# A change to a kernel

A Trainium2 kernel in Tile. Each change is traced through the code before it is run; then its result is given, and at the end why.

## The inputs

From the reference program:

~~~python
D_MODEL = 1024
BATCH = 1
SEQ = 1024
DEPTH = 1
N_META = 16
EPS = 1e-6
D_FF = 2816
CHUNK = 64
A_DK = 128
A_DV = 128
A_HEADS = D_MODEL // A_DV
A_CONV = 4
A_WK = A_HEADS * A_DK
A_WV = A_HEADS * A_DV
B_N = 64
B_HEADS = D_MODEL // B_N
B_W = B_HEADS * B_N
W_LORA = 64
AA_LORA = 64
G_LORA = 160
B_GN_EPS = B_N * 1e-5
B_COLS = 3 * B_W + W_LORA + AA_LORA + G_LORA
IN_SIZES = (A_WK, A_WK, A_WV, A_WV, A_HEADS, A_HEADS, B_COLS, D_MODEL, D_MODEL)
IN_TOTAL = sum(IN_SIZES)
kernel_name = "meta_macaron_deltanet_rwkv7_hybrid"
_drawn_inputs = setup_inputs
def setup_inputs(seed: int = 0) -> dict:
    key = jax.random.key(seed)
    ks = jax.random.split(key, 32)
    f32 = jnp.float32
    def nrm(k, shape, scale):
        return jax.random.normal(k, shape, f32) * scale
    def gain(k, shape):
        return 1.0 + 0.02 * jax.random.normal(k, shape, f32)
    dt = jnp.exp(jax.random.uniform(ks[8], (DEPTH, A_HEADS), f32, np.log(1e-3), np.log(1e-1)))
    return {
        "x": nrm(ks[0], (BATCH, SEQ, D_MODEL), 1.0),
        "meta_tokens": nrm(ks[1], (N_META, D_MODEL), 1.0),
        "ffn1_norm": gain(ks[2], (DEPTH, D_MODEL)),
        "ffn1_w_gu": nrm(ks[3], (DEPTH, D_MODEL, 2 * D_FF), D_MODEL ** -0.5),
        "ffn1_w_down": nrm(ks[4], (DEPTH, D_FF, D_MODEL), D_FF ** -0.5),
        "mix_norm": gain(ks[5], (DEPTH, D_MODEL)),
        "w_in": nrm(ks[6], (DEPTH, D_MODEL, IN_TOTAL), D_MODEL ** -0.5),
        "a_conv_w": nrm(ks[7], (DEPTH, A_CONV, 2 * A_WK + A_WV), A_CONV ** -0.5),
        "a_log_rate": jnp.log(jax.random.uniform(ks[9], (DEPTH, A_HEADS), f32, 1.0, 16.0)),
        "a_dt_bias": dt + jnp.log(-jnp.expm1(-dt)),
        "a_out_norm": gain(ks[10], (DEPTH, A_DV)),
        "b_shift_mu": jax.random.uniform(ks[11], (DEPTH, B_COLS), f32, 0.0, 1.0),
        "b_w0": jax.random.uniform(ks[12], (DEPTH, B_W), f32, -6.5, -1.5),
        "b_w_up": nrm(ks[13], (DEPTH, W_LORA, B_W), 0.5 * W_LORA ** -0.5),
        "b_a0": nrm(ks[14], (DEPTH, B_W), 0.1),
        "b_a_up": nrm(ks[15], (DEPTH, AA_LORA, B_W), AA_LORA ** -0.5),
        "b_g_up": nrm(ks[16], (DEPTH, G_LORA, B_W), G_LORA ** -0.5),
        "b_k_k": 0.85 + 0.05 * jax.random.normal(ks[17], (DEPTH, B_W), f32),
        "b_k_a": 1.0 + 0.05 * jax.random.normal(ks[18], (DEPTH, B_W), f32),
        "b_r_k": nrm(ks[19], (DEPTH, B_HEADS, B_N), 0.1),
        "b_ln_gain": gain(ks[20], (DEPTH, B_W)),
        "b_ln_bias": nrm(ks[21], (DEPTH, B_W), 0.02),
        "w_out": nrm(ks[22], (DEPTH, D_MODEL, D_MODEL), D_MODEL ** -0.5),
        "ffn2_norm": gain(ks[23], (DEPTH, D_MODEL)),
        "ffn2_w_gu": nrm(ks[24], (DEPTH, D_MODEL, 2 * D_FF), D_MODEL ** -0.5),
        "ffn2_w_down": nrm(ks[25], (DEPTH, D_FF, D_MODEL), D_FF ** -0.5),
        "final_norm": gain(ks[26], (D_MODEL,)),
    }
def setup_inputs(seed=0):
    import zlib
    import numpy as np
    out = dict(_drawn_inputs(seed))
    spreads = {}
    factors = {'ffn1_norm': 5.68,
     'mix_norm': 3.77,
     'a_out_norm': 30.28,
     'b_w_up': 8.0,
     'b_a0': 6.094,
     'b_k_k': 151.496,
     'b_k_a': 4.226,
     'b_ln_gain': 200.0,
     'b_ln_bias': 200.0,
     'ffn2_norm': 23.717,
     'final_norm': 22.074}
    for name, (base, spread) in spreads.items():
        noise = np.random.default_rng([zlib.crc32(name.encode()), seed]).standard_normal(out[name].shape)
        drawn = base * np.exp(spread * noise) if base else spread * noise
        out[name] = __import__('jax').numpy.asarray(drawn.astype(out[name].dtype))
    for name, factor in factors.items():
        out[name] = (out[name] * factor).astype(out[name].dtype)
    return out
~~~

## The kernel

This version passes the check below. Parts that the changes do not touch are left out, as marked.

~~~python
import math
from contextlib import ExitStack
import numpy as np
import concourse.bass as bass
import concourse.tile as tile
from concourse import mybir
F32 = mybir.dt.float32
F32R = mybir.dt.float32r
AF = mybir.ActivationFunctionType
ALU = mybir.AluOpType
P = 128
D = 1024
KD = D // P
NMETA = 16
SEQ = 1024
T = NMETA + SEQ
DFF = 2816
NF = DFF // P
GROUPS = [6, 6, 5, 5]
SEGS = [(0, 528, 16), (528, 512, 0)]
FULL = 512
CB = 64
NCB = FULL // CB
CA = 128
NCA = FULL // CA
NPAIR = NCB // 2
NBLK = 4 * (2 * NPAIR + NCA)
CDEC = math.exp(-0.5)
EPS = 1e-6
NJ = 8
WB = 2
AHEAD = 1
S1 = 3
HK = KD // 2
HF = NF // 2
NTMP = 8
PK = {}
# ... lines 38 to 43 left out
NPK = _c
CK = {}
# ... lines 46 to 50 left out
NCK = _c
NSB = CK["rsA"][0]
def shape_constants():
    c = np.zeros((P, NCK), np.float32)
    def put(name, a):
        o, w = CK[name]
        c[: a.shape[0], o : o + w] = a
    r = np.arange(P)
    put("ones", np.ones((P, P)))
    put("ident", np.eye(P))
    blk = (r[:, None] // 64 == r[None, :] // 64).astype(np.float32)
    put("bd", blk)
    put("cmat", np.eye(P) - blk / 64.0)
    i = r[:, None] % 64
    t = np.arange(64)[None, :]
    put("mB", np.concatenate([(i < t), (i <= t)], 1).astype(np.float32))
    put("mA", np.where(r[:, None] <= r[None, :], 0.0, -1e30))
    im = np.arange(64)[:, None] % 32
    put("mBm", (im < np.arange(16)[None, :]).astype(np.float32))
    rs = np.ones(528)
    rs[0] = 0
    rs[16::64] = 0
    put("rsB", np.tile(rs, (P, 1)))
# ... lines 74 to 76 left out
    put("rsA", np.tile(rs, (P, 1)))
# ... lines 78 to 85 left out
def build(tc, nc, a):
    ctx = ExitStack()
    with ctx:
        g = K()
        g.tc, g.nc, g.a = tc, nc, a
        nc.scalar.preload_act_table_set("natural_log_exp_and_others")
        const = ctx.enter_context(tc.tile_pool(name="const", bufs=1))
        wp = ctx.enter_context(tc.tile_pool(name="wp", bufs=2))
        dram = ctx.enter_context(tc.tile_pool(name="dram", bufs=1, space=bass.MemoryType.DRAM))
        g.mmctx = ctx.enter_context(ExitStack())
        main_banks(g, 2, 3, 8)
        g.const, g.wp, g.dram = const, wp, dram
        g.ck = const.tile([P, NSB], F32, name="ck")
        nc.gpsimd.dma_start(g.ck[:, :P], a["ck"][:, :P])
        g.pk = const.tile([P, NPK], F32, name="pk")
        nc.gpsimd.dma_start(g.pk, a["pk"])
        def pv(n):
            o, w = PK[n]
            return g.pk[:, o : o + w]
        nc.vector.tensor_scalar(pv("omu"), pv("mu"), -1.0, 1.0, op0=ALU.mult, op1=ALU.add)
        nc.vector.tensor_scalar(pv("oka"), pv("ka"), -1.0, 1.0, op0=ALU.mult, op1=ALU.add)
        for n in ("w0", "a0"):
            nc.vector.tensor_scalar(pv(n), pv(n), -1.0, None, op0=ALU.mult)
        g.C = lambda n: g.ck[:, CK[n][0] : CK[n][0] + CK[n][1]]
        g.V = lambda n, i=0: g.pk[:, PK[n][0] + i : PK[n][0] + i + 1]
        hdr = [dram.tile([KD, P, sn], F32, name=f"hdr{s}") for s, (_, sn, _) in enumerate(SEGS)]
        mdr = [dram.tile([NJ, P, FULL], F32, name=f"mdr{s}") for s in range(2)]
        g.hdr, g.mdr = hdr, mdr
        g.sdr = dram.tile([NJ, 2, P, P], F32, name="sdr")
        g.gdr = [dram.tile([NJ, FULL], F32, name=f"gdr{s}") for s in range(2)]
        g.rdr = dram.tile([P, FULL], F32, name="rdr")
        g.h2dr = dram.tile([KD, P, FULL], F32, name="h2dr")
        g.h3dr = dram.tile([KD, P, FULL], F32, name="h3dr")
        g.hid = dram.tile([NF, P, T], F32, name="hid")
        g.worder, g.wready, g.wfetched, g.wused = list(weight_order()), [], 0, 0
        ffn1(g)
        middle(g)
        ffn2(g)
def split(g, src, hi, lo):
    g.nc.scalar.activation(hi, src, AF.Copy)
    g.nc.vector.tensor_tensor(lo, src, hi.bitcast(F32), op=ALU.subtract)
LORA = (56, 57, 58)
USES = {"segment": LORA, "new_b": (48, 40, 32), "new_a": (8, 0, 16), "gates": (24, 59, 67)}
def schedule():
    last = 2 * NJ - 1
    yield "segment", 0
    for act in ("new_b", "new_a", "operands", "inverses"):
        yield act, 0
    for it in range(last + 1):
        if it == NJ - 1:
# ... lines 136 to 140 left out
        for act in order.split():
            if act == "segment":
                yield act, 1
            elif act[-1] == "+":
                yield act[:-1], it + 1
            else:
                yield act, it
REGULAR = "merge_blocks new_b+ new_a+ chains operands+ inverses+ gates finish"
SWITCH = "gates segment new_b+ new_a+ merge_blocks operands+ chains finish inverses+"
FINAL = "gates merge_blocks chains fill finish"
def weight_order():
    def down_order(n):
        f = 0
        for G in GROUPS:
            for _ in range(2 if f + G == NF else 1):
                for m in range(KD):
                    yield f"wdn{n}", (m, slice(None), slice(f, f + G)), G
            f += G
    def tiles(cts, j=0):
        for ct in cts:
            yield "win", (ct + j % NJ,), KD
    yield from down_order(1)
    for act, it in schedule():
        yield from tiles(USES.get(act, ()), 0 if act == "segment" else it)
    for _ in range(2):
        for m in range(KD):
            yield "wout", (m,), KD
    yield from down_order(2)
def fetchw(g):
    name, idx, kk = g.worder[g.wfetched]
    g.wfetched += 1
    raw = g.wp.tile([P, KD, P], F32, name="wraw", tag="wraw", bufs=2)
    g.nc.sync.dma_start(raw[:, :kk, :], g.a[name][idx])
    w = g.wp.tile([P, 2, KD, P], F32R, name="w", tag="w", bufs=WB)
    split(g, raw[:, :kk, :], w[:, 0, :kk, :], w[:, 1, :kk, :])
    g.wready.append((name, idx, w))
def loadw(g, name, *idx):
    while g.wfetched < min(g.wused + 1 + AHEAD, len(g.worder)):
        fetchw(g)
    g.wused += 1
    n, i, w = g.wready.pop(0)
    assert (n, i) == (name, idx)
    return w
def main_banks(g, w, n, banks=6):
    g.mmctx.close()
    g.mmw = w
    pool = lambda name, bufs: g.mmctx.enter_context(
        g.tc.tile_pool(name=name, bufs=bufs, space=bass.MemoryType.PSUM, reuse_waits="tile"))
    g.mm = pool("mm", n)
    g.mx = pool("mx", banks - n * w)
def mm_tile(g, name, n=512):
    t = g.mm.tile([P, 512 * g.mmw], F32, name=name, tag="mm")
    o = 512 - n // 2 if n > 512 else 0
    return t[:, o : o + n]
def mm3(g, ps, w, kk, rhs):
    n = 3 * kk
    i = 0
    for k in range(kk):
        hi, lo = rhs(k)
        for l, r in ((w[:, 0, k, :], hi), (w[:, 0, k, :], lo), (w[:, 1, k, :], hi)):
            g.nc.tensor.matmul(ps, lhsT=l, rhs=r, start=i == 0, stop=i == n - 1)
            i += 1
class Rms:
    def __init__(self, g, sq, n, add_on=None):
        self.g, self.sq, self.n, self.acc, self.k = g, sq, n, None, 0
        self.eng = add_on or g.nc.vector
    def square(self, src):
        t = self.sq()
        self.g.nc.scalar.activation(t[:, : self.n], src, AF.Square)
        return t
    def add(self, src):
        t = self.square(src)
        if self.acc is not None:
            nxt = self.sq()
            self.eng.tensor_tensor(nxt[:, : self.n], self.acc[:, : self.n], t[:, : self.n], op=ALU.add)
            t = nxt
        self.acc = t
    def finish(self, out, last=None):
        g, nc = self.g, self.g.nc
        ts = [self.acc] + ([] if last is None else [self.square(last)])
        for c0, cn in halves(self.n):
            ps = g.mx.tile([P, 512], F32, name="nps", tag="mx")
            for i, t in enumerate(ts):
                nc.tensor.matmul(ps[:, :cn], lhsT=g.C("ones"), rhs=t[:, c0 : c0 + cn],
                                 start=i == 0, stop=i == len(ts) - 1)
            o = out[:, c0 : c0 + cn]
            nc.scalar.activation(o, ps[:, :cn], AF.Ln, bias=g.V("eps"), scale=1.0 / D)
            nc.scalar.activation(o, o, AF.Exp, scale=-0.5)
def rstd(g, sp, src, n, on_pe):
    nc = g.nc
    rs = sp.tile([P, n], F32, name="nrs", tag="nrs", bufs=2)
    sq = lambda: sp.tile([P, n], F32, name="nsq", tag="nsq", bufs=3)
    if on_pe:
        ps = [g.mx.tile([P, 512], F32, name="nps", tag="mx")[:, :cn] for _, cn in halves(n)]
        for k in range(KD):
            t = sq()
            nc.scalar.activation(t, src(k), AF.Square)
            for p, (c0, cn) in zip(ps, halves(n)):
                nc.tensor.matmul(p, lhsT=g.C("ones"), rhs=t[:, c0 : c0 + cn], start=k == 0, stop=k == KD - 1)
# ... lines 240 to 243 left out
    else:
        r = Rms(g, sq, n, nc.gpsimd)
        for k in range(KD):
            r.add(src(k))
        r.finish(rs)
    return rs
def first_half(g, sp, hs, gname, n, b, on_pe):
    src = lambda k: hs[k][:, :n]
    rs = rstd(g, sp, src, n, on_pe)
    for k in range(KD):
        g.nc.vector.scalar_tensor_tensor(src(k), src(k), g.V(gname, k), rs, op0=ALU.mult, op1=ALU.mult)
        bk = b["21" if k >= HK else "11"][:, k % HK]
        split(g, src(k), bk[:, 0, :], bk[:, 1, :])
def second_half(g, sp, hs, gname, n, b, on_pe):
    nc = g.nc
    src = lambda k: hs[k][:, n : 2 * n]
    rs = rstd(g, sp, src, n, on_pe)
    def put(name, k, x):
        split(g, x, b[name][:, k, 0, :], b[name][:, k, 1, :])
    for k in range(HK):
        x11, x12, x22 = hs[k][:, :n], src(k), src(k + HK)
        for i, x in ((k, x12), (k + HK, x22)):
            nc.vector.scalar_tensor_tensor(x, x, g.V(gname, i), rs, op0=ALU.mult, op1=ALU.mult)
        nc.vector.tensor_tensor(x11, x12, x11, op=ALU.subtract)
        t3 = sp.tile([P, n], F32, name="t3", tag="nsq", bufs=3)
        nc.gpsimd.tensor_tensor(t3, x22, x12, op=ALU.subtract)
        nc.vector.tensor_tensor(x12, x22, x11, op=ALU.subtract)
        put("t2", k, x12)
        put("t3", k, t3)
    for k in range(HK):
        put("t1", k, hs[k][:, :n])
    for k in range(HK):
        x21 = hs[k + HK][:, :n]
        nc.gpsimd.tensor_tensor(x21, x21, src(k), op=ALU.subtract)
        put("t4", k, x21)
    for k in range(HK):
        put("22", k, src(k + HK))
def quarters(g, which, p, gu):
    nc = g.nc
    a = g.wp.tile([P, KD, P], F32, name="wraw", tag="wraw", bufs=2)
    nc.sync.dma_start(a, g.a[f"wgu{which}"][p, gu])
    c = g.wx.tile([P, KD, P], F32, name="wrx", tag="wrx")
    nc.sync.dma_start(c, g.a[f"wgu{which}"][p + HF, gu])
    w = {}
    def put(pool, tag, bufs, src, *names):
        t = pool.tile([P, 2, src.shape[1], P], F32R, name=tag, tag=tag, bufs=bufs)
        split(g, src, t[:, 0], t[:, 1])
        for i, n in enumerate(names):
            w[n] = t[:, :, i * HK : (i + 1) * HK]
    a11, a12, a21, a22 = a[:, :HK], a[:, HK:], c[:, :HK], c[:, HK:]
    yield w
    put(g.wp, "w", WB, a, "11", "12")
    yield
    put(g.wx, "w22", 2, a22, "22")
    nc.gpsimd.tensor_tensor(a22, a21, a22, op=ALU.add)
    nc.gpsimd.tensor_tensor(a21, a11, a21, op=ALU.subtract)
    nc.gpsimd.tensor_tensor(a11, a22, a11, op=ALU.subtract)
    nc.gpsimd.tensor_tensor(a12, a12, a11, op=ALU.subtract)
    yield
    put(g.wx, "w24", 1, a, "s2", "s4")
    yield
    put(g.wp, "w", WB, c, "s3", "s1")
    yield
def all_steps(q):
    w = next(q)
    for _ in q:
        pass
    return w
def gate_up(g, which, n, w, b):
    nc = g.nc
    def product(wn, bn):
        l, r = w[wn], b[bn]
        ps = mm_tile(g, "pg", n)
        for c0, cn in halves(n):
            i = 0
            for k in range(HK):
                for x, y in ((0, 0), (0, 1), (1, 0)):
                    nc.tensor.matmul(ps[:, c0 : c0 + cn], lhsT=l[:, x, k, :], rhs=r[:, k, y, c0 : c0 + cn],
                                     start=i == 0, stop=i == 3 * HK - 1)
                    i += 1
        return ps
    def add(o, x, y, eng=nc.vector):
        eng.tensor_tensor(o, x, y, op=ALU.add)
    with g.tc.tile_pool(name="gs", bufs=1, reuse_waits="tile") as sp:
        tile = lambda name: sp.tile([P, n], F32, name=name, tag="gs", bufs=10)
        for p in range(HF):
            for gu in range(2):
                step = lambda: None
                if (p, gu) == (HF - 1, 1):
                    fetchw(g)
                else:
                    q = quarters(g, which, *((p, 1) if gu == 0 else (p + 1, 0)))
                    nxt = next(q)
                    step = lambda: next(q)
                c11, c12, c21, c22 = c = [tile(x) for x in ("c11", "c12", "c21", "c22")]
                nc.scalar.activation(c11, product("11", "11"), AF.Copy)
                p2 = product("12", "21")
                step()
                add(c12, c11, product("s2", "t2"))
                add(c11, c11, p2)
                add(c21, c12, product("s3", "t3"))
                step()
                add(c12, c12, product("s4", "22"))
                p4 = product("22", "t4")
                step()
                p5 = product("s1", "t1")
                add(c22, c21, p5)
                add(c21, c21, p4)
                add(c12, c12, p5)
                step()
                if gu == 0:
                    gate = c
                    for x in c:
                        g.last_silu = nc.scalar.activation(x, x, AF.Silu)
                else:
                    for i, (x, y) in enumerate(zip(c, gate)):
                        nc.vector.tensor_tensor(x, x, y, op=ALU.mult)
                        nc.sync.dma_start(g.hid[p + HF * (i // 2)][:, i % 2 * n : (i % 2 + 1) * n], x)
                w = nxt
def down(g, sp, hs, which, chunks, hooks, bufs):
    nc = g.nc
    tot = sum(n for _, n in chunks)
    f0 = 0
    for G in GROUPS:
        hid = []
        for f in range(f0, f0 + G):
            raw = sp.tile([P, tot], F32, name="hr", tag="hr", bufs=2)
            nc.sync.dma_start(raw, g.hid[f][:, :tot])
            hd = sp.tile([P, 2, tot], F32R, name="hd", tag="hd", bufs=bufs)
            split(g, raw, hd[:, 0, :], hd[:, 1, :])
            hid.append(hd)
        last = f0 + G == NF
        if last:
            hooks.before_last()
        for ci, cs in enumerate([[c] for c in chunks] if last else [chunks]):
            for m in range(KD):
                wd = loadw(g, f"wdn{which}", m, slice(None), slice(f0, f0 + G))
                for t0, n in cs:
                    pd = mm_tile(g, "pd", n)
                    for c0, cn in halves(n):
                        sl = slice(t0 + c0, t0 + c0 + cn)
                        mm3(g, pd[:, c0 : c0 + cn], wd, G, lambda k: (hid[k][:, 0, sl], hid[k][:, 1, sl]))
                    hv = hs[m][:, t0 : t0 + n]
                    nc.vector.scalar_tensor_tensor(hv, pd, 0.5, hv, op0=ALU.mult, op1=ALU.add)
                if last:
                    hooks.after_block(ci, m)
        f0 += G
def ffn1(g):
    tc, nc = g.tc, g.nc
    n = T // 2
    with ExitStack() as ctx:
        g.wx = ctx.enter_context(tc.tile_pool(name="wx", bufs=1, reuse_waits="tile"))
        bp = ctx.enter_context(tc.tile_pool(name="f1b", bufs=1, side="right", reuse_waits="tile"))
        b = {x: bp.tile([P, HK, 2, n], F32R, name=f"b{x}") for x in ("22", "t4", "t1", "21", "t3", "t2", "11")}
        with tc.tile_pool(name="f1n", bufs=1, reuse_waits="tile") as sp:
            hs = [sp.tile([P, T], F32, name=f"h{k}") for k in range(KD)]
            for s in range(2):
                for k in range(KD):
                    sl = slice(s * n, (s + 1) * n)
                    (nc.sync if s or k % 2 else nc.scalar).dma_start(hs[k][:, sl], g.a["hT"][k][:, sl])
            w = all_steps(quarters(g, 1, 0, 0))
            nc.sync.dma_start(g.ck[:, P:], g.a["ck"][:, P:NSB])
            first_half(g, sp, hs, "g1", n, b, True)
            second_half(g, sp, hs, "g1", n, b, True)
        gate_up(g, 1, n, w, b)
    xctx = ExitStack()
    with tc.tile_pool(name="f1", bufs=1, reuse_waits="tile") as sp:
        hs = [sp.tile([P, T], F32, name=f"h{k}") for k in range(KD)]
        for k in range(KD):
            nc.scalar.dma_start(hs[k], g.a["hT"][k])
        hooks = K()
        def before_last():
            g.upctx = ExitStack()
            g.up = g.upctx.enter_context(tc.tile_pool(name="up", bufs=1, side="right", reuse_waits="tile"))
            g.un = xctx.enter_context(tc.tile_pool(name="un", bufs=1, side="right", reuse_waits="tile"))
            with tc.issue_after(g.last_silu.ins):
                nc.scalar.preload_act_table_set("natural_log_exp_and_others")
            hooks.rms = [Rms(g, lambda: g.un.tile([P, 528], F32, name="nsq", tag="nsq", bufs=4), n)
                         for _, n, _ in SEGS]
            hooks.todo = []
        def after_block(s, m):
            t0, n, _ = SEGS[s]
            r = hooks.rms[s]
            r.add(hs[m][:, t0 : t0 + n])
            nc.sync.dma_start(g.hdr[s][m], hs[m][:, t0 : t0 + n])
            if m == KD - 1:
                rs = g.un.tile([P, 528], F32, name="nrs", tag="nrs", bufs=2)
                r.finish(rs)
                if s == 0:
                    g.u = []
                    hooks.todo = [(k, rs) for k in range(KD)]
                else:
                    nc.sync.dma_start(g.rdr, rs[:, :n])
            if s == 1:
                k, rs = hooks.todo.pop(0)
                t = g.un.tile([P, 528], F32, name="nt", tag="nt", bufs=3)
                nc.vector.scalar_tensor_tensor(t, hs[k][:, :528], g.V("gm", k), rs, op0=ALU.mult, op1=ALU.mult)
                g.u.append(u_tile(g, t))
        hooks.before_last, hooks.after_block = before_last, after_block
        down(g, sp, hs, 1, [c[:2] for c in SEGS], hooks, 8)
        xctx.close()
def ffn2(g):
    tc, nc = g.tc, g.nc
    n = FULL
    main_banks(g, 1, 6, 8)
    with ExitStack() as ctx:
        g.wx = ctx.enter_context(tc.tile_pool(name="wx", bufs=1, reuse_waits="tile"))
        bp = ctx.enter_context(tc.tile_pool(name="f2b", bufs=1, reuse_waits="tile"))
        b = {x: bp.tile([P, HK, 2, n], F32R, name=f"b{x}") for x in ("11", "21")}
        with tc.tile_pool(name="f2n", bufs=1, reuse_waits="tile") as sp:
            hs = [sp.tile([P, SEQ], F32, name=f"hh{k}") for k in range(KD)]
            for s in range(2):
                for k in range(KD):
                    nc.sync.dma_start(hs[k][:, s * n : (s + 1) * n], g.hdr[1][k] if s else g.h2dr[k])
            first_half(g, sp, hs, "g2", n, b, True)
            for m, ho in wout(g, g.mg, lambda m: hs[m][:, n:]):
                nc.sync.dma_start(g.h3dr[m], ho)
            g.upctx.close()
            bp = ctx.enter_context(tc.tile_pool(name="f2c", bufs=1, side="right", reuse_waits="tile"))
            b.update({x: bp.tile([P, HK, 2, n], F32R, name=f"b{x}") for x in ("22", "t4", "t1", "t3", "t2")})
            w = all_steps(quarters(g, 2, 0, 0))
            second_half(g, sp, hs, "g2", n, b, False)
        gate_up(g, 2, n, w, b)
    with tc.tile_pool(name="f2", bufs=1, reuse_waits="tile") as sp:
        hs = [sp.tile([P, SEQ], F32, name=f"hh{k}") for k in range(KD)]
        for s in range(2):
            for k in range(KD):
                nc.scalar.dma_start(hs[k][:, s * n : (s + 1) * n], g.h3dr[k] if s else g.h2dr[k])
        hooks = K()
        hooks.before_last = lambda: None
        big = lambda name: sp.tile([P, 4, n], F32, name=name, tag="hd", bufs=8)
        def after_block(s, m):
            blk = lambda k: hs[k][:, s * n : (s + 1) * n]
            if m == 0:
                a = hooks.a = big("fa")
                it = iter(range(100))
                hooks.rms = Rms(g, lambda: a[:, next(it) % 3, :], n)
            if m < KD - 1:
                hooks.rms.add(blk(m))
                return
            rs = hooks.a[:, 3, :]
            hooks.rms.finish(rs, blk(m))
            o4 = [big("fo") for _ in range(s + 1)]
            for k in range(KD):
                o = o4[k // 4 % len(o4)][:, k % 4, :]
                if k % 3 == 2:
                    nc.scalar.activation(o, blk(k), AF.Identity, scale=g.V("gf", k))
# ... lines 491 to 496 left out
def middle(g):
    tc, nc = g.tc, g.nc
    g.mmctx.close()
    with ExitStack() as ctx:
        g.ch = ctx.enter_context(tc.tile_pool(name="ch", bufs=2, space=bass.MemoryType.PSUM, reuse_waits="tile"))
        ctx.callback(g.mmctx.close)
        ep = lambda name, bufs=1: ctx.enter_context(tc.tile_pool(name=name, bufs=bufs, reuse_waits="tile"))
# ... lines 504 to 506 left out
        g.carB = ms.tile([P, 27], F32, name="carB")
        g.carA = ms.tile([P, 24, 3], F32, name="carA")
        g.nrate = ms.tile([P, 1], F32, name="nrate")
        nc.scalar.activation(g.nrate[64:72], g.V("lr")[64:72], AF.Exp)
        nc.vector.tensor_scalar(g.nrate[64:72], g.nrate[64:72], -1.0, None, op0=ALU.mult)
        g.BKp = ms.tile([P, NCB // 2, 2, P], F32, name="BKp")
        nc.gpsimd.memset(g.BKp, 0.0)
        g.Yb = [ms.tile([P, 2 * NPAIR, CB], F32, name=f"Yb{i}") for i in range(2)]
        g.Ya = [ms.tile([P, NCA, CA], F32, name=f"Ya{i}") for i in range(2)]
        g.XA = ms.tile([CB, NCA, 2, 2, 16], F32, name="XA")
        g.Ub = ms.tile([115, 32, 32], F32, name="Ub")
        for t in (*g.Yb, *g.Ya, g.XA, g.Ub):
            nc.gpsimd.memset(t, 0.0)
        g.bkpm = ms.tile([P, 2, 64], F32, name="bkpm")
        nc.gpsimd.memset(g.bkpm, 0.0)
        g.bkm = ms.tile([P, 64], F32, name="bkm")
        nc.gpsimd.memset(g.bkm, 0.0)
        g.uvm = [ms.tile([64, P], F32, name=f"uvm{i}") for i in range(2)]
# ... lines 525 to 534 left out
def fill(g, q):
    nc = g.nc
    def add(m):
        ho = tmp_tile(g, "ho")[:, :FULL]
        nc.sync.dma_start(ho, g.hdr[0][m][:, SEGS[0][2] :])
        return ho
    for m, ho in wout(g, merged(g, 0, range(NJ)), add):
        nc.sync.dma_start(g.h2dr[m], ho)
    g.mg = merged(g, 1, range(NJ - 1))
def tmp_tile(g, name, w=528):
    return g.st.tile([P, w], F32, name=name, tag="tmp", bufs=NTMP)
def ch3(ap, c):
    return ap.rearrange("p (a b) -> p a b", b=c)
def segment(g, s):
    nc = g.nc
    t0, n, off = SEGS[s]
    if s:
# ... lines 552 to 554 left out
        for k in range(KD):
            hk = tmp_tile(g, "uh")
            nc.sync.dma_start(hk[:, :n], g.hdr[s][k])
            nc.vector.scalar_tensor_tensor(hk[:, :n], hk[:, :n], g.V("gm", k), rs[:, :n], op0=ALU.mult, op1=ALU.mult)
            g.u.append(u_tile(g, hk[:, :n]))
    main_banks(g, *((1, S1) if s else (2, 2)))
    c = g.seg = K()
    c.s, c.n, c.off, c.u = s, n, off, g.u
    lora(g, c)
def u_tile(g, src):
    uk = g.up.tile([P, 2, 528], F32R, name="uk", tag="uk", bufs=8)
    n = src.shape[-1]
    split(g, src, uk[:, 0, :n], uk[:, 1, :n])
    return uk
def merged(g, s, js):
    mg = []
    for j in js:
        mr = tmp_tile(g, "mr")
        g.nc.sync.dma_start(mr[:, :FULL], g.mdr[s][j])
        mg.append(u_tile(g, mr[:, :FULL]))
    return mg
def wout(g, mg, add):
    for m in range(KD):
        ho = add(m)
        w = loadw(g, "wout", m)
        ps = mm_tile(g, "pwo")
        mm3(g, ps, w, KD, lambda k: (mg[k][:, 0, :FULL], mg[k][:, 1, :FULL]))
        g.nc.vector.tensor_tensor(ho, ps, ho, op=ALU.add)
        yield m, ho
def proj(g, c, ct, full=False):
    w = loadw(g, "win", ct)
    lo, n = (c.off, FULL) if full else (0, c.n)
    ps = mm_tile(g, "pp", n)
    for c0, cn in halves(n):
        sl = slice(lo + c0, lo + c0 + cn)
        mm3(g, ps[:, c0 : c0 + cn], w, KD, lambda k: (c.u[k][:, 0, sl], c.u[k][:, 1, sl]))
    return ps
def shifted(g, c, ct, i, name, tag="tmp"):
    nc, n = g.nc, c.n
    ps = proj(g, c, ct)
    o = g.st.tile([P, 531], F32, name=name, tag=tag, bufs=NTMP if tag == "tmp" else 1)
# ... lines 596 to 604 left out
    return o
def sigm(nc, e, src, **kw):
    nc.scalar.activation(e, src, AF.Exp, **kw)
    nc.scalar.activation(e, e, AF.Ln, bias=1.0)
    nc.scalar.activation(e, e, AF.Exp, scale=-1.0)
def lora(g, c):
# ... lines 611 to 615 left out
    c.ws, c.as_ = [g.st.tile([P, 528], F32R, name=x, tag=x)[:, :n] for x in ("ws", "as")]
# ... lines 617 to 621 left out
    c.gd = g.st.tile([P, 2, FULL], F32R, name="gds", tag="gds")
# ... lines 623 to 631 left out
    nc.vector.tensor_tensor(m[sl, :n], m[sl, :n], x[sl, :n], op=ALU.add)
    nc.vector.tensor_scalar(m[sl, :n], m[sl, :n], g.nrate[sl], None, op0=ALU.mult)
    rs = tmp_tile(g, "rsA")[sl, :n]
    nc.sync.dma_start(rs, g.a["ck"][sl, NSB + 16 - off : NSB + 16 - off + n])
    nc.vector.tensor_tensor_scan(c3[sl, :n], rs, m[sl, :n], 0.0, op0=ALU.mult, op1=ALU.add)
    sigm(nc, c3[0:64, :n], c3[0:64, :n], scale=-1.0)
    c.g3 = g.st.tile([96, FULL], F32R, name="g3", tag="g3")
# ... lines 639 to 643 left out
    tk = g.st.tile([P, NCA, 24], F32, name="tk", tag="tk", bufs=2)
    ps = g.mx.tile([P, 512], F32, name="tkp", tag="mx")
# ... lines 646 to 649 left out
    nc.vector.tensor_copy(tk[:, :, 0:16], pv)
    nc.vector.tensor_scalar(tk[:, :, 16:24], pv[:, :, 0:8], -1.0, None, op0=ALU.mult)
    c.tk = tk
    if c.s == 0:
        tkm = g.st.tile([16, 24], F32, name="tkm", tag="tkm")
        ps = g.mx.tile([P, 512], F32, name="tkp2", tag="mx")
        nc.tensor.matmul(ps[:16, :16], lhsT=c3[:, 0:16], rhs=g.C("sel"), start=True, stop=True)
        nc.vector.tensor_copy(tkm[:, 0:16], ps[:16, :16])
        nc.vector.tensor_scalar(tkm[:, 16:24], ps[:16, 0:8], -1.0, None, op0=ALU.mult)
        c.tkm = tkm
        c.c3m = g.st.tile([72, 16], F32, name="c3m", tag="c3m")
        nc.vector.tensor_copy(c.c3m[64:72], c3[64:72, 0:16])
def halves(n):
    return [(0, n // 2), (n // 2, n // 2)] if n > 512 else [(0, n)]
def colsum_rsqrt(g, lhsT, sq, out, n, scale, eps, bias=None, pool="mx"):
    nc = g.nc
    for c0, cn in halves(n):
        ps = getattr(g, pool).tile([P, 512], F32, name="cs", tag=pool)
        nc.tensor.matmul(ps[:, :cn], lhsT=lhsT, rhs=sq[:, c0 : c0 + cn], start=True, stop=True)
        nc.scalar.activation(out[:, c0 : c0 + cn], ps[:, :cn], AF.Ln, bias=eps, scale=scale)
    if bias is None:
        nc.scalar.activation(out[:, :n], out[:, :n], AF.Exp, scale=-0.5)
    else:
        nc.scalar.activation(out[:, :n], out[:, :n], AF.Exp, scale=-0.5, bias=bias)
def new_b(g, it):
# ... lines 675 to 684 left out
    up = st.tile([P, 3, P], F32R, name="up", tag="up")
# ... lines 686 to 689 left out
    for c0, cn in halves(n):
        pw = g.mx.tile([P, 512], F32, name="pw", tag="mx")
# ... lines 692 to 695 left out
        pa = g.mx.tile([P, 512], F32, name="pa", tag="mx")
# ... lines 697 to 704 left out
    EN = sw
# ... lines 706 to 709 left out
    gam = q.gam = st.tile([P, NCB], F32, name="gam", tag="gam", bufs=2)
    nc.gpsimd.tensor_copy(gam.unsqueeze(2), ELx[:, :, CB : CB + 1])
    if meta:
        elm = q.elm = st.tile([P, 17], F32, name="elm", tag="elm", bufs=2)
# ... lines 714 to 716 left out
    UV = q.UV = st.tile([P, NCB, P], F32, name="UV", tag="UV", bufs=2)
    UVq = UV.rearrange("p (a q) m -> p a q m", q=2)
    k = shifted(g, c, 40 + j, 8 + j, "kB")
    ps = g.mx.tile([P, 512], F32, name="vbp", tag="mx")
# ... lines 721 to 726 left out
    if meta:
        ps = g.mx.tile([P, 512], F32, name="vbm", tag="mx")
# ... lines 729 to 739 left out
    BK = q.BK = st.tile([P, NPAIR, 4, CB], F32, name="BK", tag="BK")
# ... lines 741 to 743 left out
    AR = q.AR = st.tile([P, NCB, 2, CB], F32, name="AR", tag="AR", bufs=2)
    nc.vector.tensor_tensor(AR[:, :, 0, :], ch3(kkn[:, fs], CB), ELx[:, :, 0:CB], op=ALU.mult)
    if meta:
        arm = q.arm = st.tile([P, 16], F32, name="arm", tag="arm", bufs=2)
# ... lines 748 to 751 left out
    bv = q.bv = st.tile([P, FULL], F32, name="bv", tag="bv", bufs=2)
    nc.vector.scalar_tensor_tensor(bv, r[:, fs], V("rk", j), k[:, fs], op0=ALU.mult, op1=ALU.mult)
    ps = g.mx.tile([P, 512], F32, name="bon", tag="mx")
# ... lines 755 to 757 left out
def new_a(g, q):
# ... lines 759 to 761 left out
    kq = q.kq = st.tile([P, 2, 528], F32, name="kq", tag="kq", bufs=2)
    for wi, base in ((0, 8), (1, 0), (2, 16)):
# ... lines 764 to 781 left out
        if wi < 2:
            nc.scalar.activation(sg[:, :n], acc[:, :n], AF.Square)
            colsum_rsqrt(g, g.C("ones"), sg, sg, n, 1.0, V("eps"), bias=V("lnq") if wi == 1 else None)
            nc.vector.tensor_tensor(kq[:, wi, :n], acc[:, :n], sg[:, :n], op=ALU.mult)
    Va = q.Va = st.tile([P, NCA, P], F32, name="Va", tag="Va", bufs=2)
    ps = g.mx.tile([P, 512], F32, name="vap", tag="mx")
# ... lines 788 to 790 left out
    if meta:
        vkm = q.vkm = st.tile([16, 2, P], F32, name="vkm", tag="vkm", bufs=2)
        ps = g.mx.tile([P, 512], F32, name="vmp", tag="mx")
        nc.tensor.matmul(ps[:16, 0:P], lhsT=acc[:, 0:16], rhs=g.C("ident"), start=True, stop=True)
        nc.scalar.activation(vkm[:, 0, :], ps[:16, 0:P], AF.Copy)
def operands(g, q):
# ... lines 797 to 802 left out
    LT = q.LT = st.tile([P, 2, NPAIR, 2, P], F32, name="LT", tag="LT", bufs=2)
    for p in range(NPAIR):
# ... lines 805 to 807 left out
        ps = g.mx.tile([P, 512], F32, name="grb", tag="mx")
# ... lines 809 to 815 left out
    if meta:
        nc.vector.tensor_copy(g.bkpm[0:64, 0, :], g.bkm[0:64, :])
        nc.vector.tensor_copy(g.bkpm[64:128, 1, :], g.bkm[64:128, :])
        ps = g.mx.tile([P, 512], F32, name="gbm", tag="mx")
        for h in range(2):
            nc.tensor.matmul(ps[:64, h * 16 : h * 16 + 16], lhsT=g.bkpm[:, h, :], rhs=q.arm, start=True, stop=True)
        ltm = q.ltm = st.tile([64, 2, 16], F32, name="ltm", tag="ltm", bufs=2)
# ... lines 823 to 825 left out
    E = ch3(tmp("E", 512), CA)
    E2 = ch3(tmp("E2", 512), CA)
    kts = st.tile([P, NCA], F32, name="kts", tag="kts")
# ... lines 829 to 832 left out
    for i in range(NCA):
        nc.vector.scalar_tensor_tensor(E[:, i, :], gpv[:, i, :], c.tk[:, i, 8 + j : 9 + j], g.C("mA"),
                                       op0=ALU.subtract, op1=ALU.min)
    nc.scalar.activation(E, E, AF.Exp)
    nc.scalar.activation(eg, gp, AF.Exp)
    nc.vector.tensor_tensor(kts.unsqueeze(2), gpv[:, :, CA - 1 : CA], gcol, op=ALU.subtract)
    nc.scalar.activation(kts, kts, AF.Exp)
    egl = q.egl = st.tile([P, NCA], F32, name="egl", tag="egl", bufs=2)
    nc.gpsimd.tensor_copy(egl.unsqueeze(2), ch3(eg, CA)[:, :, CA - 1 : CA])
    nc.gpsimd.tensor_tensor(E2, E, c.tk[:, :, 16 + j : 17 + j].to_broadcast([P, NCA, CA]), op=ALU.mult)
    attn = q.attn = st.tile([P, NCA, CA], F32, name="attn", tag="attn", bufs=2)
    UA = q.UA = st.tile([P, NCA, CA], F32, name="UA", tag="UA", bufs=1)
    for b in range(2):
        ps = g.mx.tile([P, 512], F32, name="gra", tag="mx")
# ... lines 847 to 854 left out
    if meta:
        gm = g.mx.tile([P, 512], F32, name="gm", tag="mx")
        selh = g.C("ident")[64:72, 64 + j : 65 + j].to_broadcast([8, P])
        nc.tensor.matmul(gm[:16, :16], lhsT=selh[:, :16], rhs=c.c3m[64:72], start=True, stop=True)
        em = q.em = st.tile([16, 3, 16], F32, name="em", tag="em", bufs=2)
        gcm = c.tkm[:, 8 + j : 9 + j]
        nc.vector.tensor_scalar(em[:, 0, :], gm[:16, :16], gcm, None, op0=ALU.subtract)
        nc.vector.tensor_tensor(em[:, 0, :], em[:, 0, :], g.C("mA")[:16, :16], op=ALU.min)
        nc.vector.tensor_scalar(em[:, 1, 0:1], gm[:16, 15:16], gcm, None, op0=ALU.subtract)
        nc.scalar.activation(em[:, 1, 0:1], em[:, 1, 0:1], AF.Exp)
        nc.scalar.activation(em[:, 0, :], em[:, 0, :], AF.Exp)
        gm2 = g.mx.tile([P, 512], F32, name="gm2", tag="mx")
        nc.tensor.matmul(gm2[:16, :16], lhsT=kq[:, 0, 0:16], rhs=kq[:, 0, 0:16], start=True, stop=True)
        nc.vector.tensor_tensor(em[:, 0, :], em[:, 0, :], gm2[:16, :16], op=ALU.mult)
        nc.vector.tensor_scalar(em[:, 2, :], em[:, 0, :], c.tkm[:, 16 + j : 17 + j], None, op0=ALU.mult)
    inverse_inputs(g, q)
    BKt = q.BKt = st.tile([P, NCB, P], F32, name="BKt", tag="BKt", bufs=2)
    for b in range(2):
        ps = g.mx.tile([P, 512], F32, name="bkt", tag="mx")
# ... lines 874 to 876 left out
    if meta:
        btm = q.btm = st.tile([64, P], F32, name="btm", tag="btm")
        ps = g.mx.tile([P, 512], F32, name="btp", tag="mx")
        nc.tensor.matmul(ps[:64, 0:P], lhsT=g.bkm, rhs=g.C("ident"), start=True, stop=True)
        nc.scalar.activation(btm, ps[:64, 0:P], AF.Copy)
    ktl = q.ktl = st.tile([P, NCA, P], F32, name="ktl", tag="ktl", bufs=2)
    ps = g.mx.tile([P, 512], F32, name="ktp", tag="mx")
    for i in range(NCA):
        nc.tensor.transpose(ps[:, i * P : (i + 1) * P], kq[:, 0, off + i * CA : off + (i + 1) * CA], g.C("ident"))
    nc.vector.tensor_tensor(ktl, ch3(ps, P), kts.unsqueeze(2).to_broadcast([P, NCA, P]), op=ALU.mult)
    if meta:
        vkm = q.vkm
        ps = g.mx.tile([P, 512], F32, name="vmp", tag="mx")
# ... lines 890 to 892 left out
    SA = q.SA = st.tile([P, P], F32, name="SA", tag="SA", bufs=2)
    SB = q.SB = st.tile([P, P], F32, name="SB", tag="SB", bufs=2)
# ... lines 895 to 899 left out
def inverse_inputs(g, q):
    nc = g.nc
    scr = g.dram.tile([NBLK, 32, 32], F32, name="scr", tag="scr", bufs=2)
# ... lines 903 to 910 left out
    if q.s == 0:
        scm = g.dram.tile([3, 16, 16], F32, name="scm", tag="scm", bufs=2)
# ... lines 913 to 918 left out
def inverses(g, q):
    nc, st = g.nc, g.st
    meta = q.s == 0
    U = g.Ub
# ... lines 923 to 925 left out
    scX = g.dram.tile([NBLK, 32, 2, 16], F32, name="scX", tag="scX", bufs=2)
    scY = g.dram.tile([NBLK + 3, 16, 2, 32], F32, name="scY", tag="scY", bufs=2)
    X = st.tile([115, 32, 16], F32, name="Xb", tag="Xb")
    Yt = st.tile([115, 16, 32], F32, name="Yt", tag="Yt")
    tmb = st.tile([115, 144], F32, name="tb", tag="tb")
# ... lines 931 to 946 left out
    Xc = q.Xc = st.tile([P, 12, 2, 16], F32, name="Xc", tag="Xc")
# ... lines 948 to 955 left out
    if meta:
        ym = q.ym = st.tile([48, 3, 16], F32, name="ym", tag="ym")
# ... lines 958 to 960 left out
def merge_blocks(g, q):
# ... lines 962 to 965 left out
    T1 = st.tile([P, 12, 32], F32, name="T1", tag="T1")
    nat = lambda ap: ap.rearrange("p r c -> p c r")
    ps = g.ch.tile([P, 512], F32, name="iv1", tag="ch")
# ... lines 969 to 979 left out
    ps2 = g.ch.tile([P, 512], F32, name="iv2", tag="ch")
# ... lines 981 to 992 left out
    ps3 = g.ch.tile([P, 512], F32, name="iv3", tag="ch")
    T64 = st.tile([P, NCA, 64], F32, name="T64", tag="T1")
# ... lines 995 to 998 left out
    ps4 = g.ch.tile([P, 512], F32, name="iv4", tag="ch")
# ... lines 1000 to 1003 left out
def chains(g, q):
# ... lines 1005 to 1007 left out
    S, SB = q.SA, q.SB
# ... lines 1009 to 1012 left out
    pt = lambda name: g.ch.tile([P, 512], F32, name=name, tag="ch")
    if meta:
# ... lines 1015 to 1018 left out
        rhm = st.tile([48, P], F32, name="rhm", tag="rhB", bufs=1)
# ... lines 1020 to 1027 left out
        for h in range(2):
            nc.vector.tensor_scalar(SB[hs(h), hs(h)], ps[hs(h), :64], q.elm[hs(h), 16:17], None, op0=ALU.mult)
        ps = pt("am1")
        nc.tensor.matmul(ps[:16, :P], lhsT=ym[0:16, 2, :], rhs=q.vkm[:, 0, :], start=True, stop=True)
        vnm = st.tile([16, P], F32, name="vnm", tag="rhA", bufs=1)
# ... lines 1033 to 1037 left out
    yb = q.yb = st.tile([P, FULL], F32, name="yb", tag="yb")
    def chunk_a(i):
# ... lines 1040 to 1042 left out
        rh = st.tile([P, P], F32, name="rhA", tag="rhA", bufs=1)
# ... lines 1044 to 1046 left out
        vn = st.tile([P, P], F32, name="vn", tag="vn", bufs=2)
# ... lines 1048 to 1055 left out
    def chunk_b(i):
# ... lines 1057 to 1062 left out
        rh = st.tile([P, P], F32, name="rhB", tag="rhB", bufs=1)
# ... lines 1064 to 1076 left out
        sg = st.tile([P, P], F32, name="sgam", tag="sgam", bufs=1)
        nc.gpsimd.tensor_scalar(sg, SB, gam, None, op0=ALU.mult)
        for h in range(2):
            nc.vector.scalar_tensor_tensor(SB[hs(h), hs(h)], p3[hs(h), :64], gam[hs(h)], sg[hs(h), hs(h)],
# ... lines 1081 to 1089 left out
def gates(g, q):
# ... lines 1091 to 1093 left out
    up = st.tile([P, 3, P], F32R, name="ug", tag="ug")
# ... lines 1095 to 1099 left out
    zg = q.zg = st.tile([P, FULL], F32, name="zg", tag="zg")
# ... lines 1101 to 1103 left out
    gs = st.tile([P, FULL], F32, name="gs", tag="ro")
# ... lines 1105 to 1107 left out
    gg = q.gg = st.tile([P, FULL], F32, name="gg", tag="gg")
# ... lines 1109 to 1114 left out
def finish(g, q):
# ... lines 1116 to 1118 left out
    ro = st.tile([P, FULL], F32, name="ro", tag="ro")
    nc.scalar.activation(sq, oa, AF.Square)
    colsum_rsqrt(g, g.C("ones"), sq, ro, FULL, 1.0 / P, V("eps"), pool="ch")
    nc.vector.tensor_tensor(oa, oa, ro, op=ALU.mult)
    nc.vector.scalar_tensor_tensor(oa, oa, V("aog"), zg, op0=ALU.mult, op1=ALU.mult)
    sq = q.BKt[:, 0:4, :].rearrange("p c m -> p (c m)")
    rg = st.tile([P, FULL], F32, name="rg", tag="ro")
    nc.scalar.activation(sq, yb, AF.Square)
    colsum_rsqrt(g, g.C("bd"), sq, rg, FULL, 1.0 / 64, V("gneps"), pool="ch")
    nc.vector.scalar_tensor_tensor(yb, yb, V("lng", j), rg, op0=ALU.mult, op1=ALU.mult)
    nc.vector.scalar_tensor_tensor(yb, yb, V("lnb", j), q.bv, op0=ALU.add, op1=ALU.add)
# ... lines 1130 to 1133 left out
    else:
        g.mg.append(u_tile(g, yb))
ACTIONS = {"new_a": new_a, "operands": operands, "inverses": inverses, "merge_blocks": merge_blocks, "chains": chains,
           "gates": gates, "finish": finish, "fill": fill}
def layout(inp):
    f = lambda n: np.asarray(inp[n])
    A = np.ascontiguousarray
    out = {}
    h = np.concatenate([f("meta_tokens"), f("x")[0]], 0)
    out["hT"] = A(h.T).reshape(KD, P, T)
    def gu(w):
        return A(w.reshape(KD, P, 2, NF, P).transpose(3, 2, 1, 0, 4))
    def down(w):
        return A(w.reshape(NF, P, KD, P).transpose(2, 1, 0, 3))
    out["wgu1"], out["wdn1"] = gu(f("ffn1_w_gu")[0]), down(f("ffn1_w_down")[0])
    out["wgu2"], out["wdn2"] = gu(f("ffn2_w_gu")[0]), down(f("ffn2_w_down")[0])
    w = f("w_in")[0]
    z = lambda n: np.zeros((D, n), w.dtype)
    q, be, al, B, ga, gb = np.split(w, [4096, 4104, 4112, 7472, 8496], axis=1)
# ... lines 1153 to 1155 left out
    wu, au, gup = f("b_w_up")[0], f("b_a_up")[0], f("b_g_up")[0]
    t = lambda m: m.reshape(m.shape[0], NJ, P).transpose(1, 0, 2)
    dup = lambda m: np.concatenate([m, m], 0)
    out["upwa"] = A(np.stack([t(dup(wu)), t(dup(au))], 2))
    g3 = np.concatenate([gup[P:]] * 3 + [np.zeros_like(gup[P:])], 0)
    out["upg"] = A(np.stack([t(gup[:P]), t(g3)], 2))
    pk = np.zeros((P, NPK), np.float32)
    def put(name, v, w=None):
        o, ww = PK[name]
        v = np.asarray(v)
        pk[: v.shape[0], o : o + ww] = v
    col = lambda v: np.asarray(v).reshape(-1, P).T
    put("g1", col(f("ffn1_norm")[0]))
# ... lines 1169 to 1196 left out
def kernel(**inputs):
    import concourse.bacc as _bacc
    import concourse.tile as _tile
    from concourse.bass_utils import run_bass_kernel_spmd as _run
    nc = _bacc.Bacc("TRN2", target_bir_lowering=False, num_devices=1)
    arrays = layout(inputs)
    a = {k: nc.dram_tensor(f"in_{k}", v.shape, mybir.dt.from_np(v.dtype), kind="ExternalInput").ap()
         for k, v in arrays.items()}
    a["out"] = nc.dram_tensor("out_0_dram", (KD, P, SEQ), F32, kind="ExternalOutput").ap()
    with _tile.TileContext(nc) as tc:
        build(tc, nc, a)
    r = _run(nc, [{f"in_{k}": v for k, v in arrays.items()}], core_ids=[0])
# ... lines 1209 to 1211 left out
~~~

## The check

Each version is built for the chip and then run in the instruction-level simulator with its race detector on. The run must end, and the outputs must be finite and agree with the reference within bounds. A version can fail by a data race, a semaphore race, a deadlock, NaN or inf, wrong values, a read of memory that it has not written, or a refusal by the build. The simulator fills memory that was never written with NaN and refuses most reads of bytes that still belong to an earlier tile. Tile gives a tile its slot at its first write; tiles of one tag take their slots in the order in which the code first writes them, while other ready work may be reordered; a deadlock over slots is found when the kernel is built. The race detector takes semaphore waits and drains, with what follows from them, as order. Queue order serves between TensorE's matmuls and transposes, except in the row-tile case below; on another engine it does not order a compute instruction's write after an earlier compute instruction's read, whatever the distance. It also counts as data races, when nothing orders them, two engines on one PSUM bank and 32-partition quadrant, reads included; two matmuls from different row tiles of one tiling mode into one bank and quadrant; and two Pool instructions in which different Q7 cores both read or both write the same 16 partitions, the cores being counted from each operand's start partition. A wait on an engine's compute instruction covers its earlier compute instructions. Most reads of SBUF or PSUM bytes last written under another tensor's name are refused, padding included.

## Change 1, to the kernel above

~~~diff
--- before.py
+++ after.py
@@ -165,8 +165,11 @@
     for _ in range(2):
         for m in range(KD):
             yield "wout", (m,), KD
+    yield None
     yield from down_order(2)
 def fetchw(g):
+    if not g.worder[g.wfetched]:
+        del g.worder[g.wfetched]
     name, idx, kk = g.worder[g.wfetched]
     g.wfetched += 1
     raw = g.wp.tile([P, KD, P], F32, name="wraw", tag="wraw", bufs=2)
@@ -175,7 +178,7 @@
     split(g, raw[:, :kk, :], w[:, 0, :kk, :], w[:, 1, :kk, :])
     g.wready.append((name, idx, w))
 def loadw(g, name, *idx):
-    while g.wfetched < min(g.wused + 1 + AHEAD, len(g.worder)):
+    while g.wfetched < min(g.wused + 1 + AHEAD, len(g.worder)) and g.worder[g.wfetched]:
         fetchw(g)
     g.wused += 1
     n, i, w = g.wready.pop(0)
@@ -285,25 +288,29 @@
     c = g.wx.tile([P, KD, P], F32, name="wrx", tag="wrx")
     nc.sync.dma_start(c, g.a[f"wgu{which}"][p + HF, gu])
     w = {}
-    def put(pool, tag, bufs, src, *names):
-        t = pool.tile([P, 2, src.shape[1], P], F32R, name=tag, tag=tag, bufs=bufs)
+    def put(i, src, *names):
+        t = g.wq[i][:, :, : src.shape[1], :]
         split(g, src, t[:, 0], t[:, 1])
         for i, n in enumerate(names):
             w[n] = t[:, :, i * HK : (i + 1) * HK]
     a11, a12, a21, a22 = a[:, :HK], a[:, HK:], c[:, :HK], c[:, HK:]
     yield w
-    put(g.wp, "w", WB, a, "11", "12")
+    put(0, a, "11", "12")
     yield
-    put(g.wx, "w22", 2, a22, "22")
+    put(2 + gu, a22, "22")
     nc.gpsimd.tensor_tensor(a22, a21, a22, op=ALU.add)
     nc.gpsimd.tensor_tensor(a21, a11, a21, op=ALU.subtract)
     nc.gpsimd.tensor_tensor(a11, a22, a11, op=ALU.subtract)
     nc.gpsimd.tensor_tensor(a12, a12, a11, op=ALU.subtract)
     yield
-    put(g.wx, "w24", 1, a, "s2", "s4")
+    put(4, a, "s2", "s4")
     yield
-    put(g.wp, "w", WB, c, "s3", "s1")
+    put(1, c, "s3", "s1")
     yield
+def weight_tiles(g):
+    new = lambda pool, name, k: pool.tile([P, 2, k, P], F32R, name=name, tag=name)
+    g.wq = [g.wp.tile([P, 2, KD, P], F32R, name="w", tag="w", bufs=WB) for _ in range(2)]
+    g.wq += [new(g.wx, "w22", HK), new(g.wx, "w22b", HK), new(g.wx, "w24", KD)]
 def all_steps(q):
     w = next(q)
     for _ in q:
@@ -328,13 +335,12 @@
         tile = lambda name: sp.tile([P, n], F32, name=name, tag="gs", bufs=10)
         for p in range(HF):
             for gu in range(2):
-                step = lambda: None
                 if (p, gu) == (HF - 1, 1):
-                    fetchw(g)
+                    q = (fetchw(g) if i == 0 else 0 for i in range(4))
                 else:
                     q = quarters(g, which, *((p, 1) if gu == 0 else (p + 1, 0)))
                     nxt = next(q)
-                    step = lambda: next(q)
+                step = lambda: next(q)
                 c11, c12, c21, c22 = c = [tile(x) for x in ("c11", "c12", "c21", "c22")]
                 nc.scalar.activation(c11, product("11", "11"), AF.Copy)
                 p2 = product("12", "21")
@@ -353,8 +359,9 @@
                 step()
                 if gu == 0:
                     gate = c
+                    g.silus = []
                     for x in c:
-                        g.last_silu = nc.scalar.activation(x, x, AF.Silu)
+                        g.silus.append(nc.scalar.activation(x, x, AF.Silu))
                 else:
                     for i, (x, y) in enumerate(zip(c, gate)):
                         nc.vector.tensor_tensor(x, x, y, op=ALU.mult)
@@ -401,6 +408,7 @@
                 for k in range(KD):
                     sl = slice(s * n, (s + 1) * n)
                     (nc.sync if s or k % 2 else nc.scalar).dma_start(hs[k][:, sl], g.a["hT"][k][:, sl])
+            weight_tiles(g)
             w = all_steps(quarters(g, 1, 0, 0))
             nc.sync.dma_start(g.ck[:, P:], g.a["ck"][:, P:NSB])
             first_half(g, sp, hs, "g1", n, b, True)
@@ -416,7 +424,9 @@
             g.upctx = ExitStack()
             g.up = g.upctx.enter_context(tc.tile_pool(name="up", bufs=1, side="right", reuse_waits="tile"))
             g.un = xctx.enter_context(tc.tile_pool(name="un", bufs=1, side="right", reuse_waits="tile"))
-            with tc.issue_after(g.last_silu.ins):
+            with ExitStack() as after:
+                for x in g.silus:
+                    after.enter_context(tc.issue_after(x.ins))
                 nc.scalar.preload_act_table_set("natural_log_exp_and_others")
             hooks.rms = [Rms(g, lambda: g.un.tile([P, 528], F32, name="nsq", tag="nsq", bufs=4), n)
                          for _, n, _ in SEGS]
@@ -461,6 +471,7 @@
             g.upctx.close()
             bp = ctx.enter_context(tc.tile_pool(name="f2c", bufs=1, side="right", reuse_waits="tile"))
             b.update({x: bp.tile([P, HK, 2, n], F32R, name=f"b{x}") for x in ("22", "t4", "t1", "t3", "t2")})
+            weight_tiles(g)
             w = all_steps(quarters(g, 2, 0, 0))
             second_half(g, sp, hs, "g2", n, b, False)
         gate_up(g, 2, n, w, b)
~~~

### Trace

1. Hunks in diff order.
 - `weight_order` gains a `None` entry between the last `wout` and `down_order(2)`.
 - `fetchw` deletes that entry when it stands at `g.wfetched`.
 - `loadw` stops prefetching at it.
 - `quarters.put` writes slices of five held tiles `g.wq[0..4]` instead of making a tile each time.
 - `weight_tiles` makes them: two of tag `w` (pool `wp`, `WB = 2`), then `w22`, `w22b`, `w24` in `wx`.
 - `gate_up` moves the last trip's `fetchw` from the top to the first `step()`.
 - `g.silus` holds four Silu instructions in place of `g.last_silu`.
 - `ffn1` calls `weight_tiles`, and its preload goes behind all four Silus.
 - `ffn2` calls `weight_tiles` after `g.upctx.close()`.

2. Shapes and space. `g.wq[i][:, :, : src.shape[1], :]` gives [P, 2, 8, P] for `a` and `c` and [P, 2, 4, P] for `a22`. `w22` and `w22b` are made with HK = 4, so the slice is whole. `wx` formerly held two `w22` slots of 2·4·128·4 = 4096 B and one `w24` of 8192 B. It now holds 4096 + 4096 + 8192 B, the same total. `new` passes no `bufs`, and the pool has `bufs=1`, so each tag has one slot. The inner `for i, n` reuses `i` only after `g.wq[i]` has been read. Dtype and engines are those of the old `split`, so operand legality does not move.

3. Who reads what in one trip? The program order is: products "11" and "12", step 1, products "s2" and "s3", step 2, products "s4" and "22", step 3, product "s1", step 4. The steps of the next quarter write wq[0], wq[2+gu], wq[4] and wq[1].
 - Step 1 overwrites wq[0] ("11", "12"); both products are already issued.
 - Step 3 overwrites wq[4] ("s2", "s4"); "s4" was issued before it.
 - Step 4 overwrites wq[1] ("s3", "s1"); "s1" is `p5`, issued before it.
 - Step 2 comes before product "22". Does it destroy the current "22"? At (0,0) the current block is in wq[2], from `quarters(g, 1, 0, 0)`; the next call is (0, 1), so it writes wq[3]. At (0,1) the current block is in wq[3] and the next call (1, 0) writes wq[2]. At (5,0) and (5,1) it alternates the same way. Closed by `put(2 + gu, a22, "22")`.

4. Are the overwrites held behind the PE reads? They are now accesses to one tile, not slot reuse. The ACT write of hi and the DVE write of lo come after TensorE reads, and the next ACT write of hi also comes after the DVE read of `hi.bitcast(F32)`. Tile tracks read-after-write and write-after-read from the tile's access history and emits the semaphores, so each write waits for the earlier matmuls. Each wait points back in program order, so no cycle arises from them.

5. Generator counts. `quarters` yields once for `w` and four times after the puts; `gate_up` calls `next(q)` once and `step()` four times. On trip (10, 1) `q` is a generator of four items, and four `step()` calls take exactly four. No StopIteration occurs. `w = nxt` at that trip repeats an old value, and nothing uses it afterwards. `q` is rebound only at the top of a trip, so `lambda: next(q)` sees the right one.

6. Slots of tag `w` in `ffn1`. wq[0] is first written by `put(0, ...)`, wq[1] by `put(1, ...)`, the same order as their creation. Both slots are held through `gate_up`. Trip (10,1) asks for a third tile in `fetchw`. Is a slot free there? After step 1 of trip (10,0), wq[0] holds the last quarter; its last reader is product "12" of (10,1), and `fetchw` stands after that. wq[0] has no later accessor, so its release depends only on earlier work. At the top of the trip, where the old call stood, products "11" and "12" would still have been ahead. The next fetch is in `down`'s first `loadw`; it takes wq[1], whose last reader is `p5`. No cycle.

7. Slots in `ffn2`, and the sentinel. Let X be the index of `None`. The last `wout` load has `wused = X-1`, and the limit is X+1. Fetching stops at X since `g.worder[X]` is `None`. Without that stop, a ready `wdn2` tile would hold one slot until `down`, and wq[0] and wq[1] would want two. With it, the two latest `wout` tiles release after their `mm3`, and both slots are free for wq. Closed by `and g.worder[g.wfetched]`.

8. Indices afterwards. `fetchw` on trip (10,1) of `ffn2` sees `None` at X, deletes it, and reads the first `down_order(2)` entry; `wfetched` becomes X+1. The first `loadw("wdn2", ...)` has `wused = X`, limit X+2, fetches one more, pops the first, and the assert matches. At the end `g.wfetched < min(..., len(g.worder))` is tested before the index, with the shortened list's length, so no index passes the end. Earlier in the list `None` is never reached: the `wout` of `fill` prefetches only the second `wout` group. The schedule is partly left out, but its entries are untouched.

9. `wraw` has two slots. The fetch on trip (10,1) takes a slot last used by an earlier `a`, whose readers are in finished steps. All lie earlier in program order.

10. PSUM. `mm_tile` calls and the order of products and adds are the same. In `ffn1` there are three two-bank tiles; moving `fetchw` adds no PSUM access. The neighbours of its split on ACT and DVE are the c11 copy and the c12 add, with no shared bytes.

11. Preload. `g.silus` is emptied on each `gu == 0` trip, so at the end it holds the four of p = 10, each with `.ins` as before. The nested `issue_after` blocks add one edge per Silu, all on ACT and all to earlier instructions. Is any Silu left behind the table switch? Fewer can be than with the single edge. A cycle would need a Silu to depend on the preload; none does. The printed lines do not show how nested blocks combine; at least one edge applies either way.

12. Written before read. Each wq view is written under its own tile before its first product: in `ffn1` and `ffn2`, `all_steps` performs all four puts, names 11, 12, 22, s2, s4, s3 and s1. `w22b` is first written at step 2 of trip (0,0) and first read at (0,1). Partial tiles of `fetchw` are read only for k < kk in `mm3`.

13. Weighing. No fault was found. The riskiest new access is the pair of held `w` tiles beside prefetched weights, which would deadlock over two slots; the `None` stop in `loadw` and the `fetchw` placed after product "12" close it. The in-place rewrite of "22" is closed by `2 + gu`. The forecast is that the version passes, with a small doubt left on the nested `issue_after`.

Verdict before the run: it passes the check (chance of passing: 88 in 100).

### Result

The version passed the check.

## Why change 1 passed

A near version deadlocked:

~~~text
DeadlockException: Deadlock detected!
Tile wrx_25500 (needed by I-25501, InstDMACopy from kernel.py::286) is waiting for a slot of tag 'wrx' (without tag= or offset=, a tile's tag is its name) of pool 'wx' (bufs=1); all of that tag's slots are held by wrx_25377.
Tile w_25371 (needed by I-25389, InstActivation from kernel.py::125) is waiting for a slot of tag 'w' (without tag= or offset=, a tile's tag is its name) of pool 'wp' (bufs=2); all of that tag's slots are held by w_25331, w_25370.
[cut]
~~~

From that version to this one:

~~~diff
--- before.py
+++ after.py
@@ -166,6 +166,9 @@
         for m in range(KD):
             yield "wout", (m,), KD
+    yield None
     yield from down_order(2)
 def fetchw(g):
+    if not g.worder[g.wfetched]:
+        del g.worder[g.wfetched]
     name, idx, kk = g.worder[g.wfetched]
     g.wfetched += 1
@@ -176,5 +179,5 @@
     g.wready.append((name, idx, w))
 def loadw(g, name, *idx):
-    while g.wfetched < min(g.wused + 1 + AHEAD, len(g.worder)):
+    while g.wfetched < min(g.wused + 1 + AHEAD, len(g.worder)) and g.worder[g.wfetched]:
         fetchw(g)
     g.wused += 1
@@ -333,11 +336,10 @@
         for p in range(HF):
             for gu in range(2):
-                step = lambda: None
                 if (p, gu) == (HF - 1, 1):
-                    fetchw(g)
+                    q = (fetchw(g) if i == 0 else 0 for i in range(4))
                 else:
                     q = quarters(g, which, *((p, 1) if gu == 0 else (p + 1, 0)))
                     nxt = next(q)
-                    step = lambda: next(q)
+                step = lambda: next(q)
                 c11, c12, c21, c22 = c = [tile(x) for x in ("c11", "c12", "c21", "c22")]
                 nc.scalar.activation(c11, product("11", "11"), AF.Copy)
~~~

The riskiest point is tag `w` in `ffn2`. `weight_tiles` now keeps both of the tag's slots (`WB = 2`) for `g.wq[0]` and `g.wq[1]` through `gate_up`. The near version's `loadw`, at the last `wout`, still fetched the first `wdn2` weight. That tile is read only in `down`, after `gate_up`.

The message fits this. Slots are held by `w_25331`, likely the prefetched `wdn2` tile, and `w_25370`, likely `g.wq[0]`. `w_25371`, likely `g.wq[1]`, waits at the activation in `split` for `put(1, c, "s3", "s1")`. `wrx_25377` cannot be released until that put reads it, so `wrx_25500` waits too. In `ffn1` no `w` tile precedes `weight_tiles`, so the place is `ffn2`.

`yield None` before `down_order(2)` and `and g.worder[g.wfetched]` in `loadw` stop the prefetch. The late `wout` tiles are released after their `mm3`, leaving two slots. The delete in `fetchw` then resumes the list in order, so the assert in `loadw` holds. At the last trip `fetchw` takes the slot of `g.wq[0]`, whose last reader, product "12", is already issued.

The kernel before the change was protected because `quarters` made a fresh `w` tile for each of its two puts of tag `w` and could work with one free slot. The deciding rule, a slot only at first write and only when one is free, comes from the message and the stated check.

On a chip. No chip run of this version is shown, and a pass in the simulator leaves that open.

The trace in hindsight. The forecast was right. Step 7 decided it: "a ready `wdn2` tile would hold one slot until `down`" is what the near run reports. Step 13 credits the later `fetchw` together with the `None` stop. The near version had `fetchw` at the top of the last trip and its `ffn1` fetch must have received a slot, since later tiles of tag `w` did; so the message shows only the prefetch fault. The early `fetchw` together with the `None` stop was not run. The pass settles step 11's doubt about nested `issue_after` for the build and simulator. Steps 6 and 7 rest on printed lines.

To carry over. When tiles made afresh per use become tiles held across a phase, count the tag's slots at the phase's entry, including any tile that a prefetcher fetched for work after the phase.
